# A change to a kernel

A Trainium2 kernel in Tile for eight cores. Each change is traced through the code before it is run; then its result is given, and at the end why.

## The inputs

From the reference program:

~~~python
D_MODEL = 2048
BATCH = 1
SEQ = 256
DEPTH = 1
HEAD_DIM = 128
ROPE_THETA = 10000.0
Q_BLOCK = 128
NEG_INF = -1e30
FOX_HEADS = 6
NSA_HEADS = 4
CMP_LEN = 32
CMP_STRIDE = 16
CMP_HIDDEN = 256
SLC_LEN = 64
SLC_TOPN = 16
WIN = 512
SLC_FORCE = 1e4
DSA_HEADS = 6
DSA_KV_RANK = 256
IDX_HEADS = 16
IDX_DIM = 64
IDX_TOPK_MAX = 256
D_FF = ((8 * D_MODEL + 3 * 256 - 1) // (3 * 256)) * 256
PLE_DIM = 256
ALPHA = (2 * DEPTH) ** 0.25
BETA = (8 * DEPTH) ** -0.25
IN_COLS = sum(w for _, w in SPLITS)
kernel_name = 'hybrid_fox_nsa_dsa_deepnorm'
_drawn_inputs = setup_float32
def setup_float32(seed: int = 0) -> dict:
    key = jax.random.key(0)
    ks = jax.random.split(key, 24)
    L, D = DEPTH, D_MODEL
    cw = CMP_LEN * HEAD_DIM
    def nrm(k, shape, s):
        return jax.random.normal(k, shape, jnp.float32) * s
    return {
        'x': nrm(ks[0], (BATCH, SEQ, D), 1.0),
        'p': nrm(ks[1], (DEPTH, BATCH, SEQ, PLE_DIM), 1.0),
        'w_in': nrm(ks[2], (L, D, IN_COLS), D ** -0.5),
        'fox_f_bias': 3.0 + nrm(ks[3], (L, FOX_HEADS), 0.5),
        'nsa_pe_k': nrm(ks[4], (L, CMP_LEN, HEAD_DIM), 0.1),
        'nsa_pe_v': nrm(ks[5], (L, CMP_LEN, HEAD_DIM), 0.1),
        'nsa_cmp_k1': nrm(ks[6], (L, cw, CMP_HIDDEN), cw ** -0.5),
        'nsa_cmp_k2': nrm(ks[7], (L, CMP_HIDDEN, HEAD_DIM), CMP_HIDDEN ** -0.5),
        'nsa_cmp_v1': nrm(ks[8], (L, cw, CMP_HIDDEN), cw ** -0.5),
        'nsa_cmp_v2': nrm(ks[9], (L, CMP_HIDDEN, HEAD_DIM), CMP_HIDDEN ** -0.5),
        'dsa_kv_norm': 1.0 + nrm(ks[10], (L, DSA_KV_RANK), 0.02),
        'dsa_kv_up': nrm(ks[11], (L, DSA_KV_RANK, 2 * HEAD_DIM), DSA_KV_RANK ** -0.5),
        'w_br_fox': nrm(ks[12], (L, FOX_HEADS * HEAD_DIM, D), (FOX_HEADS * HEAD_DIM) ** -0.5),
        'w_br_nsa': nrm(ks[13], (L, NSA_HEADS * HEAD_DIM, D), (NSA_HEADS * HEAD_DIM) ** -0.5),
        'w_br_dsa': nrm(ks[14], (L, DSA_HEADS * HEAD_DIM, D), (DSA_HEADS * HEAD_DIM) ** -0.5),
        'w_out': nrm(ks[15], (L, D, D), BETA * D ** -0.5),
        'ln1_g': 1.0 + nrm(ks[16], (L, D), 0.02),
        'ln1_b': nrm(ks[17], (L, D), 0.02),
        'w_ffn_in': nrm(ks[18], (L, D, 2 * D_FF), BETA * D ** -0.5),
        'w_ffn_out': nrm(ks[19], (L, D_FF, D), BETA * D_FF ** -0.5),
        'ln2_g': 1.0 + nrm(ks[20], (L, D), 0.02),
        'ln2_b': nrm(ks[21], (L, D), 0.02),
        'w_ple_in': nrm(ks[22], (L, PLE_DIM, D), BETA * PLE_DIM ** -0.5),
        'w_ple_gate': nrm(ks[23], (L, D, D), D ** -0.5),
    }
def setup_float32(seed=0):
    import zlib
    import numpy as np
    out = dict(_drawn_inputs(seed))
    spreads = {}
    factors = {'nsa_pe_k': 8.0,
     'nsa_pe_v': 7.818,
     'nsa_cmp_k1': 3.347,
     'nsa_cmp_k2': 3.238,
     'dsa_kv_norm': 8.0,
     'ln1_g': 8.341,
     'ln1_b': 8.123,
     'ln2_g': 8.657,
     'ln2_b': 8.327,
     'fox_f_bias': 3.867}
    for name, (base, spread) in spreads.items():
        noise = np.random.default_rng([zlib.crc32(name.encode()), seed]).standard_normal(out[name].shape)
        drawn = base * np.exp(spread * noise) if base else spread * noise
        out[name] = jnp.asarray(drawn.astype(out[name].dtype))
    for name, factor in factors.items():
        out[name] = (out[name] * factor).astype(out[name].dtype)
    return out
def setup_inputs():
    return {k: jnp.asarray(v).astype(jnp.bfloat16) for k, v in setup_float32(0).items()}
~~~

## The kernel

This version passes the check below. Parts that the changes do not touch are left out, as marked.

~~~python
import numpy as np
import ml_dtypes
import concourse.bass as bass
from concourse import mybir
BF = mybir.dt.bfloat16
F32 = mybir.dt.float32
I32 = mybir.dt.int32
ALU = mybir.AluOpType
ACT = mybir.ActivationFunctionType
AX = mybir.AxisListType
ALL8 = ("core_a", "core_b", "hbm")
NEG = -1e30
ALPHA = 2.0 ** 0.25
S = 256
D = 2048
FF = 704
# ... lines 17 to 28 left out
def _rope(pos, dim):
# ... lines 30 to 34 left out
    cc = np.concatenate([c, c] * reps, 0)
    ss = np.concatenate([-s, s] * reps, 0)
    return cc.astype(np.float32), ss.astype(np.float32)
def _consts():
    bf = np.zeros((128, 1700), np.float32)
    off = {}
# ... lines 41 to 45 left out
        off[name] = (pos, n)
# ... lines 47 to 121 left out
def kernel(tc, ins, outs):
    nc = tc.nc
    out = outs[0]
    pid = nc.sync.partition_id()
    vpid = nc.vector.partition_id()
    cb, off, ccb, cf, ccf, cg = _consts()
# ... lines 128 to 131 left out
    d_ccf = nc.inline_tensor(ccf, name="c_coref32")
    d_slots = nc.inline_tensor(SLOTS, name="c_slots")
    V, A, T, G, SP = nc.vector, nc.scalar, nc.tensor, nc.gpsimd, nc.sync
    with tc.sbuf_pool(name="sb", bufs=1) as sb, tc.psum_pool(name="ps", bufs=8) as ps:
        def sbt(shape, dt, name, tag=None):
            return sb.tile(shape, dt, name=name, tag=tag or name)
        def pst(shape, dt, name):
            return ps.tile(shape, dt, name=name, tag="b")
        bufE = sbt([128, 4128], BF, "bufE")
        e2 = bufE[:, 0:4096].rearrange("p (r j t) -> p r j t", r=8, j=2)
        xT = sbt([128, 16, 256], BF, "xT")
        iq = sbt([128, 8, 32], F32, "iq")
        hs = sbt([64, 8, 15], BF, "hs")
        v1 = sbt([128, 8, 2, 128], BF, "v1")
        q1 = sbt([128, 8, 2, 32], BF, "q1")
# ... lines 147 to 153 left out
        rs = [bufB[:, 2048 * a:2048 * a + 2048].rearrange("p (r j t) -> p r j t", r=8, j=2) for a in range(2)]
        h2all = [bufA[:, 2048 * a:2048 * a + 2048].rearrange("p (r m t) -> p r m t", r=8, m=2) for a in range(2)]
        oal = [xT[:, 8 * a:8 * a + 8, :] for a in range(2)]
# ... lines 157 to 164 stand in the diff
                chain.append(i)
            return i
        cbt = sbt([128, cb.shape[1]], BF, "cbt")
        cft = sbt([128, cf.shape[1]], F32, "cft")
        cgt = sbt([128, cg.shape[1]], BF, "cgt")
        cfx = sbt([128, 432], F32, "cfx")
        flx = sbt([128, 2, 96], F32, "flx")
        xt = sbt([128, 2, D], BF, "xt", tag="xtok")
        xv = ins["x"][0].rearrange("(t p) d -> p t d", p=128)
        win = ins["w_in"][0].rearrange("(k p) c -> p k c", p=128)
        wik = sbt([128, 16, 80], BF, "wik")
        wiq = sbt([128, 2, 16, 128], BF, "wiq", tag="WC")
        wp2 = sbt([128, 16, 256], BF, "wp2", tag="WB")
        wp1 = sbt([128, 16, 256], BF, "wp1", tag="WA")
        wg = [sbt([128, 16, 256], BF, f"wg{b}") for b in range(3)]
        ccbt = sbt([128, 336], BF, "ccbt")
        ccft = sbt([128, 129], F32, "ccft")
# ... lines 182 to 184 left out
        kvg = sbt([128, 2], BF, "kvg")
        kup = sbt([128, 2, 256], BF, "kup")
        fb = sbt([6, 1], BF, "fb")
# ... lines 188 to 192 left out
        wfi = sbt([128, 16, 2, FF], BF, "wfi")
        ET = mybir.EngineType
        MS = tc.manual_schedule(engines={ET.PE, ET.DVE, ET.Activation, ET.SP, ET.Pool})
        with tc.collective(replica_groups=[list(range(8))], shared_outs=shared, sems=22) as cc, MS:
            sems = list(cc.sems)
            def bcast(sem, dst, src, repeat=None, rearrange=None):
                kw = dict(repeat=repeat) if repeat else dict(rearrange=rearrange)
                return cc.remote_dma_broadcast_einops(dst, src, remote_sem=sem, **kw)
            def C(name, p=128):
                o, n = off[name]
                return cbt[0:p, o:o + n]
# ... lines 204 to 210 left out
            A.dma_start(out=xt[:, :, 1024:1536], in_=xv[:, :, 1024:1536])
            A.dma_start(out=xt[:, :, 1536:2048], in_=xv[:, :, 1536:2048])
            A.dma_start(out=wik[:], in_=win[:, :, 5650:5730])
            A.dma_start(out=cbt[:, 128:], in_=d_cb[:, 128:])
            col = [SP.value_load(d_slots[bass.ds(pid, 1), j:j + 1], min_val=0, max_val=11874 - 256) for j in range(4)]
            for h in range(2):
                load(wiq[:, 0, 8 * h:8 * h + 8], win[:, 8 * h:8 * h + 8, bass.ds(col[0], 128)], 0)
# ... lines 218 to 224 stand in the diff
            load(pe[0:32, :], ins["nsa_pe_k"][0], 0)
            load(pe[32:64, :], ins["nsa_pe_v"][0], 0)
            load(kvg[:], ins["dsa_kv_norm"][0].rearrange("(k p) -> p k", p=128), 0)
            load(kup[:], ins["dsa_kv_up"][0].rearrange("(k p) c -> p k c", p=128), 0)
            load(cgt[:], d_cg[:, :], 0)
            for h in range(2):
                load(wiq[:, 1, 8 * h:8 * h + 8], win[:, 8 * h:8 * h + 8, bass.ds(col[3], 128)])
# ... lines 232 to 239 left out
            load(w2[32:64], ins["nsa_cmp_v2"][0].rearrange("(r p) d -> p r d", p=32), 0)
            load_wg(1)
            load_wg(2)
            for i, n in enumerate(["ln1_g", "ln1_b", "ln2_g", "ln2_b"]):
                load(lnr[16 * i:16 * i + 16, :], ins[n][0].rearrange("(k p) -> k p", p=128), 0)
            load(xo[:], xv[:, :, bass.ds(pid * 256, 256)], 0)
            load(pt[:], ins["p"][0, 0].rearrange("(t p) c -> p t c", p=128), 0)
# ... lines 247 to 302 stand in the diff
            gw = pst([128, 4], F32, "gw")
            for hh in range(4):
                T.matmul(gw[32 * hh:32 * hh + 32, :], ziq[64:80, :], cfx[64:80, 416 + 4 * hh:420 + 4 * hh], start=True, stop=True, tile_position=(64, 32 * hh))
# ... lines 306 to 310 left out
            V.tensor_tensor(ikr[:], ikt[:, 0, :], ikt[:, 1, :], ALU.add)
            gws = sbt([128, 4], F32, "gws")
            V.tensor_copy(gws[:], gw[:])
            zk = sbt([128, 2, 256], BF, "zk")
            i_k = 0
# ... lines 316 to 321 stand in the diff
            iqt = sbt([128, 2, 8, 32], F32, "iqt")
            V.tensor_tensor(iqt[:, 0], iq[:], ccft[:, 64:96].unsqueeze(1).broadcast_to([128, 8, 32]), ALU.mult)
# ... lines 324 to 332 stand in the diff
                lo = 64 * hf
                for u in range(2):
                    T.matmul(ip[:, u, :], iqr[lo:lo + 64, 4 * u:4 * u + 4, :], ikr[lo:lo + 64, :], start=True, stop=True, tile_position=(lo, 0))
# ... lines 336 to 352 stand in the diff
            scw = sbt([32, 256], F32, "scw")
            V.tensor_tensor(scw[:], scp[:], ccbt[0:32, 0:256], ALU.add)
            def topk():
                m8 = sbt([32, 8], F32, "m8")
                for _ in range(8):
                    V.max(m8[:], scw[:])
# ... lines 359 to 361 left out
                V.tensor_scalar(scw[:], scw[:], -2.0e38, NEG, ALU.is_gt, ALU.mult)
                yield
                V.tensor_tensor(drhs[0:32, :], scw[:], ccbt[0:32, 0:256], ALU.add)
                yield
            tk_it = topk()
# ... lines 367 to 398 stand in the diff
                for kt in range(16):
                    T.matmul(zpv[:, t, :], xT[:, kt, t * 128:(t + 1) * 128], wiq[:, 1, kt, :], start=(kt == 0), stop=(kt == 15))
            A.copy(zv[:], zpv[:])
            i_v = bcast(sems[3], v1[:], zv[:], repeat="R p t f -> S p R t f")
            kt1 = scr[:, 0:1024].rearrange("p (c a b) -> p c a b", c=2, a=2)
            kt0 = scr[:, 1024:1536].rearrange("p (a b) -> p a b", a=2)
            tk()
# ... lines 406 to 448 stand in the diff
            T.matmul(qrp[:], C("perm128"), q1r, start=True, stop=True)
            kdr = sbt([128, 256], BF, "kdr")
            tk()
            V.tensor_tensor(kdr[:].rearrange("p (t k) -> p t k", t=2), kt0[:, 0, :].rearrange("p (t k) -> p t k", t=2), rb[:], ALU.mult)
            qt = sbt([128, 2, 10, 32], F32, "qt")
            tk()
# ... lines 455 to 465 left out
            cc.wait_inc(sems[3], i_v, acquire=[v1[:]])
# ... lines 467 to 480 left out
            fa = sbt([6, 2, 256], F32, "fa")
# ... lines 482 to 504 left out
            def strans(pe_, P, n, name, ev):
                tp = pst([128, n, 2, P], BF, name + "tp")
                for i in range(n):
                    for kt in range(2):
                        T.transpose(tp[:, i, kt, :], pe_[:, i, kt * 128:(kt + 1) * 128], C("ident", P)[:, 0:P])
                pT = sbt([128, n, 2, P], BF, name + "pT")
                ev(pT[:], tp[:])
                return pT
            tk()
# ... lines 514 to 523 stand in the diff
                T.matmul(ds_[:, i, :], qr[:, 3 * i:3 * i + 3, :], kdr[:], start=False, stop=True)
            nmD = smax(ds_, 96, 2, "ds")
            pD, smD = sexp(ds_, nmD, 96, 2, "ds")
# ... lines 527 to 544 left out
            A.activation(hx[:, 2], hx[:, 1], ACT.Tanh, scale=0.7978845608028654)
            V.reciprocal(smD[:], smD[:])
            snorm(pD, smD, 2)
            hsnd = sbt([64, 15], BF, "hsnd")
            V.scalar_tensor_tensor(hsnd[:], hx[:, 2], 1.0, hx[:, 0], ALU.add, ALU.mult)
# ... lines 550 to 556 stand in the diff
            oT = sbt([128, 16, 32], BF, "oT")
            od = pst([128, 2, 96], F32, "od")
            for i in range(2):
                for kt in range(2):
                    T.matmul(od[:, i, :], vd[:, kt, :], pTd[:, i, kt, :], start=(kt == 0), stop=(kt == 1))
            A.copy(oT[:, 10:16, :].rearrange("p h q -> p (h q)"), od[:].rearrange("p a b -> p (a b)"))
            i_d = bcast(sems[5], oD, oT[:, 10:16, :], repeat="R p h q -> S p R h q")
# ... lines 564 to 569 left out
            i_f = bcast(sems[6], oF, oT[:, 0:6, :], repeat="R p h q -> S p R h q")
            cc.wait_inc(sems[4], i_h, acquire=[hs[:]])
# ... lines 572 to 582 left out
            T.matmul(kcr[:], C("perm128"), kcs[:], start=True, stop=True)
            kct = sbt([128, 2, 15], F32, "kct")
            V.tensor_tensor(kct[:, 0, :], kcs[:], cgt[:, 512:527], ALU.mult)
            V.tensor_tensor(kct[:, 1, :], kcr[:], cgt[:, 527:542], ALU.mult)
            kcc = sbt([128, 15], BF, "kcc")
            V.tensor_tensor(kcc[:], kct[:, 0, :], kct[:, 1, :], ALU.add)
# ... lines 589 to 594 stand in the diff
            csm = sbt([128, 1], F32, "csm")
            A.activation(cpe[:], csc[:], ACT.Exp, bias=cnm[:], accum_out=csm[:])
            V.reciprocal(csm[:], csm[:])
            V.tensor_scalar(cpe[:], cpe[:], csm[:], gsg[:, 0:1], ALU.mult, ALU.mult)
            ctp = pst([15, 128], BF, "ctp")
            T.transpose(ctp[:], cpe[:], C("ident"))
            cpT = sbt([15, 128], BF, "cpT")
            V.tensor_copy(cpT[:], ctp[:])
            on = pst([128, 128], F32, "on")
            for i in range(2):
# ... lines 605 to 613 stand in the diff
            for n, o, cnt in [("w_br_dsa", 10, 6), ("w_br_fox", 0, 6), ("w_br_nsa", 6, 4)]:
                v = ins[n][0].rearrange("(h p) c -> p h c", p=128)
                for h in range(0, cnt, cnt // 2):
                    load(wbr[:, o + h:o + h + cnt // 2], v[:, h:h + cnt // 2])
            wo = sbt([128, 16, 256], BF, "wo", tag="WA")
            wov = ins["w_out"][0].rearrange("(k p) c -> p k c", p=128)
            for i in range(4):
                load(wo[:, 4 * i:4 * i + 4], wov[:, 4 * i:4 * i + 4])
            wfiv = ins["w_ffn_in"][0].rearrange("(k p) c -> p k c", p=128)
# ... lines 623 to 629 stand in the diff
            wfo = [t[:, i] for t in (wfA, wfB, wfC) for i in range(2)]
            G.memset(wfC[64:128, 1, :], 0.0)
            for k in range(6):
                n = 128 if k < 5 else 64
                for hh in range(2):
                    load(wfo[k][0:n, hh * 1024:hh * 1024 + 1024], ins["w_ffn_out"][0, k * 128:k * 128 + n, hh * 1024:hh * 1024 + 1024])
            wpg = sbt([128, 16, 256], BF, "wpg", tag="wg0")
# ... lines 637 to 643 left out
            lno = sbt([128, 4, 2], F32, "lno")
            V.tensor_copy(lno[:], lnc[:, :, bass.ds(vpid * 2, 2)])
            cc.wait_inc(sems[5], i_d, acquire=[oD])
            cc.wait_inc(sems[6], i_f, acquire=[oF])
            cc.wait_inc(sems[7], i_n, acquire=[oN])
# ... lines 649 to 652 left out
            for a in range(2):
                for b, o_, lo, cnt in ((2, oD, 10, 6), (0, oF, 0, 6), (1, oN, 6, 4)):
# ... lines 655 to 662 left out
                    if b == 1:
                        V.tensor_tensor(mb[:, a], mx[:, a], mt_[:, a], ALU.add)
                        i_m[a] = bcast(sems[8 + a], mall[a], mb[:, a], repeat="R p m t -> S p R m t")
# ... lines 666 to 685 left out
            for a in range(2):
                cc.wait_inc(sems[8 + a], i_m[a], acquire=[mall[a]])
            onesf = sbt([8, 128], F32, "onesf", tag="drhs")
            G.memset(onesf[:], 1.0)
            hb = sbt([128, 2, 2, 128], BF, "hb", tag="zs0")
            def ln_send(h, gi, a, dst, sem, ext, nm, defer=False):
                hsd = sbt([128, 2, 130], BF, f"hsd{a}", tag=("fxp", "nsp")[a])
                n = 130 if ext else 128
                if ext:
                    V.tensor_copy(hsd[:, :, 128], lno[:, gi, :])
                    V.tensor_copy(hsd[:, :, 129], lno[:, gi + 1, :])
                for m in range(2):
                    V.tensor_scalar(hsd[:, m, 0:128], h[:, m, :], lno[:, gi, m:m + 1], None, ALU.mult)
                i1 = bcast(sems[sem], dst, hsd[:, :, 0:n], repeat="R p m t -> S p R m t")
                if defer:
                    return i1, None
                return i1, ln_stat_send(h, a, sem, nm)
            def ln_stat_send(h, a, sem, nm):
                A.copy(hb[:, 0], h)
                A.activation(hb[:, 1], h, ACT.Square)
                sp_ = pst([1, 2, 128], F32, "sp_")
                for m in range(2):
                    T.matmul(sp_[:], C("ones")[:, 0:1], hb[:, :, m, :], start=(m == 0), stop=(m == 1))
                ss = sbt([1, 256], F32, f"ss{a}", tag=("zik", "iqr")[a])
                V.tensor_copy(ss[:], sp_[:].rearrange("p a b -> p (a b)"))
                return bcast(sems[sem + 2], st[nm][:], ss[:], repeat="R p f -> S (R p) f")
            hp1 = sbt([128, 2, 2, 128], F32, "hp1", tag="iqt")
            i_l = []
            for a in range(2):
                op_ = pst([128, 2, 128], F32, "op_")
                for m in range(2):
                    for kt in range(16):
                        T.matmul(op_[:, m, :], wo[:, kt, m * 128:(m + 1) * 128], mall[a][:, kt // 2, kt % 2, :], start=(kt == 0), stop=(kt == 15))
                V.scalar_tensor_tensor(hp1[:, a], op_[:], 0.5, ax[:, a], ALU.mult, ALU.add)
# ... lines 720 to 726 stand in the diff
            ah = sbt([128, 2, 2, 128], F32, "ah", tag="cft")
            ag = sbt([128, 2, 2], F32, "ag")
            V.tensor_scalar(ag[:], lno[:, 0:2, :], ALPHA, None, ALU.mult)
            def ln1_stats(a):
                cc.wait_inc(sems[12 + a], i_l[a][1], acquire=[st[a][:]])
                sp_ = pst([128, 2, 128], F32, "stp")
                T.matmul(sp_[:], onesf[:], st[a][:].rearrange("p (a b) -> p a b", a=2), start=True, stop=True)
                V.tensor_scalar(mu1[:, a], sp_[:, 0, :], 1.0 / D, None, ALU.mult)
                V.tensor_tensor(rs1[:, a], mu1[:, a], mu1[:, a], ALU.mult)
                V.scalar_tensor_tensor(rs1[:, a], sp_[:, 1, :], 1.0 / D, rs1[:, a], ALU.mult, ALU.subtract)
                A.activation(rs1[:, a], rs1[:, a], ACT.Sqrt, bias=eps6[:, 1:2])
                V.reciprocal(rs1[:, a], rs1[:, a])
# ... lines 739 to 744 left out
            def ffn_in(a, i):
                n = 130 if a == 0 else 128
                p = pst([128, 2, 130], F32, "fp")
                if i < 5:
                    for ab in range(2):
                        for kt in range(16):
                            T.matmul(p[:, ab, 0:n], wfi[:, kt, ab, i * 128:(i + 1) * 128], hall[a][:, kt // 2, kt % 2, :], start=(kt == 0), stop=(kt == 15))
                else:
                    for kt in range(16):
                        T.matmul(p[:, 0, 0:n], wft[:, kt], hall[a][:, kt // 2, kt % 2, :], start=(kt == 0), stop=(kt == 15))
                ftmp[a, i] = p
            pend = []
            def ffn_act(a, i):
                p = ftmp.pop((a, i))
                nn = 2 if i < 5 else 1
                if a == 0:
                    V.tensor_copy(cd[:, i, 0:nn], p[:, 0:nn, 128:130])
                    if i == 5:
                        V.tensor_copy(cdx[:], p[64:128, 0, 128:130])
                u = sbt([128, 2, 128], F32, f"u{i % 2}", tag=("ikr", "iqr")[i % 2])
                sa = sbt([128, 128], BF, f"sa{i % 2}")
                mu = mu1[:, a]
                if i < 5:
                    for ab in range(2):
                        V.scalar_tensor_tensor(u[:, ab], mu, cd[:, i, ab, 0:1], p[:, ab, 0:128], ALU.mult, ALU.subtract)
                    V.tensor_tensor(u[:], u[:], rs1[:, a].unsqueeze(1).broadcast_to([128, 2, 128]), ALU.mult)
                    A.activation(sa[:], u[:, 0], ACT.Silu, scale=-1.0, bias=cd[:, i, 0, 1:2])
                else:
                    V.scalar_tensor_tensor(u[:, 0], mu, cd[:, i, 0, 0:1], p[:, 0, 0:128], ALU.mult, ALU.subtract)
                    V.tensor_tensor(u[:, 0], u[:, 0], rs1[:, a], ALU.mult)
                    V.tensor_copy(u[0:64, 1], u[64:128, 0])
                    A.activation(sa[0:64], u[0:64, 0], ACT.Silu, scale=-1.0, bias=cd[0:64, 5, 0, 1:2])
                ffn_flush()
                pend.append((a, i, u, sa))
# ... lines 779 to 785 left out
            def own_h1(a):
                for m in range(2):
                    V.tensor_tensor(ah[:, a, m, :], hp1[:, a, m, :], mu1[:, a], ALU.subtract)
                    V.tensor_tensor(ah[:, a, m, :], ah[:, a, m, :], rs1[:, a], ALU.mult)
                    V.tensor_scalar(ah[:, a, m, :], ah[:, a, m, :], ag[:, 0, m:m + 1], ag[:, 1, m:m + 1], ALU.mult, ALU.add)
            fsd = sbt([128, 2, 16, 128], BF, "fsd", tag="xtok")
            def ffn_out(a):
                for q in range(4):
                    p = pst([128, 4, 128], F32, "fo")
                    for mm in range(4):
                        m = 4 * q + mm
                        for k in range(6):
                            T.matmul(p[:, mm, :], wfo[k][:, m * 128:(m + 1) * 128], act[:, a, k, :], start=(k == 0), stop=(k == 5))
                    (V.tensor_copy if q % 2 == 0 else A.copy)(fsd[:, a, 4 * q:4 * q + 4, :], p[:])
                return bcast(sems[14 + a], rs[a], fsd[:, a].rearrange("p (s j) t -> p s j t", j=2), rearrange="R p S j t -> S p R j t")
# ... lines 801 to 815 stand in the diff
            A.copy(lng[:, :, 32], lnc[:, 3])
            def ple_cd():
# ... lines 818 to 851 stand in the diff
                V.tensor_scalar(res[:, a], prs[a][:].rearrange("p m f -> p (m f)"), c[:, 0:1], c[:, 2:3], ALU.subtract, ALU.mult)
# ... lines 853 to 868 stand in the diff
            ov = out[0].rearrange("(r a i) d -> a r i d", a=2, i=16)
            def emit_out(a, inc):
                cc.wait_inc(sems[20 + a], inc, acquire=[oal[a]])
                SP.dma_start(out=ov[a], in_=oal[a].rearrange("p r c -> p (r c)"))
            i_r = [None, None]
# ... lines 874 to 918 stand in the diff
~~~

## The check

Each version is built for the chip and then run in the instruction-level simulator with its race detector on. The run must end, and the outputs must be finite and agree with the reference within bounds. A version can fail by a data race, a semaphore race, a deadlock, NaN or inf, wrong values, a read of memory that it has not written, or a refusal by the build. The simulator fills memory that was never written with NaN and refuses most reads of bytes that still belong to an earlier tile. Tile gives a tile its slot at its first write; tiles of one tag take their slots in the order in which the code first writes them, while other ready work may be reordered; a deadlock over slots is found when the kernel is built.

## Change 1, to the kernel above

~~~diff
--- before.py
+++ after.py
@@ -157,8 +157,10 @@
         st = [sbt([8, 256], F32, f"st{i}") for i in range(4)]
         shared = [t[:] for t in (bufE, iq, hs, v1, q1, bufA, bufB, xT, *st)]
         chain = []
-        def load(out, in_, depth=3, eng=None):
+        def load(out, in_, depth=3, eng=None, after=None):
             i = (eng or SP).dma_start(out=out, in_=in_)
+            if after is not None:
+                tc.add_manual_dep(i.ins, after.ins.name, mybir.DependencyInfo(mybir.DependencyClass.Sync, mybir.DependencyReason.DATA), reason="load after send")
             if depth:
                 if len(chain) >= depth:
                     tc.add_manual_dep(i.ins, chain[-depth].ins.name, mybir.DependencyInfo(mybir.DependencyClass.Sync, mybir.DependencyReason.DATA), reason="load throttle")
@@ -218,7 +220,57 @@
             for h in range(2):
                 load(wp2[:, 8 * h:8 * h + 8], win[:, 8 * h:8 * h + 8, bass.ds(col[1], 256)], 0)
             load(cft[:], d_cf[:, :], 0)
-            load(ccft[:], d_ccf[bass.ds(pid, 1)].rearrange("o p c -> (o p) c"), 0)
+            zero = sbt([128, 256], BF, "zero")
+            G.memset(zero[:], 0.0)
+            frhs = sbt([128, 256], F32, "frhs")
+            mrhs = sbt([128, 256], BF, "mrhs")
+            drhs = sbt([128, 256], BF, "drhs")
+            one6 = sbt([6, 256], F32, "one6")
+            eps6 = sbt([128, 2], F32, "eps6")
+            G.memset(eps6[:, 0:1], 1e-6)
+            G.memset(eps6[:, 1:2], 1e-5)
+            G.memset(drhs[:], 0.0)
+            G.memset(mrhs[:], 0.0)
+            G.memset(one6[:], 1.0)
+            o_, _ = off["perm64"]
+            G.tensor_copy(cfx[:], cbt[:, o_:o_ + 432])
+            o_, _ = off["foxL0"]
+            G.tensor_copy(flx[:].rearrange("p a b -> p (a b)"), cbt[:, o_:o_ + 192])
+            wup = pst([128, 256], F32, "wup")
+            def warm(n):
+                for _ in range(n):
+                    T.matmul(wup[:], zero[:, 0:128], zero[:], start=True, stop=True)
+            warm(6)
+            for c in range(4):
+                pp = pst([128, 4, 256], BF, "pp")
+                for k in range(4):
+                    for t in range(2):
+                        kt = c * 4 + k
+                        T.transpose(pp[:, k, t * 128:(t + 1) * 128], xt[:, t, kt * 128:(kt + 1) * 128], C("ident"))
+                V.tensor_copy(xT[:, c * 4:c * 4 + 2, :], pp[:, 0:2])
+                A.copy(xT[:, c * 4 + 2:c * 4 + 4, :], pp[:, 2:4])
+                warm(3)
+            def proj(w, m=128):
+                zp = pst([m, 256], F32, "zp")
+                for kt in range(16):
+                    T.matmul(zp[:], w(kt), xT[:, kt, :], start=(kt == 0), stop=(kt == 15))
+                return zp
+            th = sbt([128, 3, 2, 2, 128], BF, "th")
+            def gate(b, m):
+                zp = proj(lambda kt: wg[b][:, kt, m * 128:(m + 1) * 128])
+                for a in range(2):
+                    A.activation(th[:, b, a, m, :].rearrange("p (r i) -> p r i", i=16), zp[:].rearrange("p (r a i) -> p r a i", a=2, i=16)[:, :, a, :], ACT.Tanh, scale=0.5)
+            SC = 128.0 ** -0.5
+            zkp = proj(lambda kt: wik[:, kt, :], 80)
+            zik = sbt([80, 256], F32, "zik")
+            V.tensor_copy(zik[:], zkp[:])
+            ziq = sbt([80, 32], F32, "ziq")
+            V.tensor_copy(ziq[64:80, :], zik[64:80, bass.ds(vpid * 32, 32)])
+            zp = proj(lambda kt: wiq[:, 0, kt, :])
+            zs0 = sbt([128, 8, 32], F32, "zs0")
+            zs0_ev = A.copy(zs0[:].rearrange("p s f -> p (s f)"), zp[:])
+            i_iq = bcast(sems[0], iq[:], zs0[:], rearrange="R p S f -> S p R f")
+            load(ccft[:], d_ccf[bass.ds(pid, 1)].rearrange("o p c -> (o p) c"), 0, after=zs0_ev)
             load(ccbt[:], d_ccb[bass.ds(pid, 1)].rearrange("o p c -> (o p) c"), 0)
             for h in range(4):
                 load(wp1[:, 4 * h:4 * h + 4], win[:, 4 * h:4 * h + 4, bass.ds(col[2], 256)])
@@ -247,56 +299,12 @@
             load(wpi[:], ins["w_ple_in"][0].rearrange("(k p) c -> p k c", p=128), 0)
             for i, n in enumerate(["ln2_g", "ln2_b"]):
                 load(lgb[:, i, :], ins[n][:, bass.ds(pid * 256, 256)].broadcast_to([128, 256]), 0)
-            zero = sbt([128, 256], BF, "zero", tag="zv")
-            G.memset(zero[:], 0.0)
-            frhs = sbt([128, 256], F32, "frhs")
-            mrhs = sbt([128, 256], BF, "mrhs")
-            drhs = sbt([128, 256], BF, "drhs")
-            one6 = sbt([6, 256], F32, "one6")
-            eps6 = sbt([128, 2], F32, "eps6")
-            G.memset(eps6[:, 0:1], 1e-6)
-            G.memset(eps6[:, 1:2], 1e-5)
-            G.memset(drhs[:], 0.0)
-            G.memset(mrhs[:], 0.0)
-            G.memset(one6[:], 1.0)
-            o_, _ = off["perm64"]
-            G.tensor_copy(cfx[:], cbt[:, o_:o_ + 432])
-            o_, _ = off["foxL0"]
-            G.tensor_copy(flx[:].rearrange("p a b -> p (a b)"), cbt[:, o_:o_ + 192])
-            wup = pst([128, 256], F32, "wup")
-            def warm(n):
-                for _ in range(n):
-                    T.matmul(wup[:], zero[:, 0:128], zero[:], start=True, stop=True)
-            warm(9)
-            for c in range(4):
-                pp = pst([128, 4, 256], BF, "pp")
-                for k in range(4):
-                    for t in range(2):
-                        kt = c * 4 + k
-                        T.transpose(pp[:, k, t * 128:(t + 1) * 128], xt[:, t, kt * 128:(kt + 1) * 128], C("ident"))
-                V.tensor_copy(xT[:, c * 4:c * 4 + 2, :], pp[:, 0:2])
-                A.copy(xT[:, c * 4 + 2:c * 4 + 4, :], pp[:, 2:4])
-                warm(4 if c < 3 else 3)
-            def proj(w, m=128):
-                zp = pst([m, 256], F32, "zp")
-                for kt in range(16):
-                    T.matmul(zp[:], w(kt), xT[:, kt, :], start=(kt == 0), stop=(kt == 15))
-                return zp
-            th = sbt([128, 3, 2, 2, 128], BF, "th")
-            def gate(b, m):
-                zp = proj(lambda kt: wg[b][:, kt, m * 128:(m + 1) * 128])
-                for a in range(2):
-                    A.activation(th[:, b, a, m, :].rearrange("p (r i) -> p r i", i=16), zp[:].rearrange("p (r a i) -> p r a i", a=2, i=16)[:, :, a, :], ACT.Tanh, scale=0.5)
-            SC = 128.0 ** -0.5
-            zkp = proj(lambda kt: wik[:, kt, :], 80)
-            zik = sbt([80, 256], F32, "zik")
-            V.tensor_copy(zik[:], zkp[:])
-            ziq = sbt([80, 32], F32, "ziq")
-            V.tensor_copy(ziq[64:80, :], zik[64:80, bass.ds(vpid * 32, 32)])
-            zp = proj(lambda kt: wiq[:, 0, kt, :])
-            zs0 = sbt([128, 8, 32], F32, "zs0")
-            A.copy(zs0[:].rearrange("p s f -> p (s f)"), zp[:])
-            i_iq = bcast(sems[0], iq[:], zs0[:], rearrange="R p S f -> S p R f")
+            fbf = sbt([6, 2], F32, "fbf")
+            kvgf = sbt([128, 2], F32, "kvgf")
+            kupg = sbt([128, 2, 256], BF, "kupg")
+            dgf = sbt([128, 2, 128], F32, "dgf", tag="zik")
+            onesF = sbt([128, 128], F32, "onesF")
+            G.memset(onesF[:], 1.0)
             ikp = pst([128, 2, 256], F32, "ikp")
             T.matmul(ikp[:, 0, :], DUP[0:64], zik[0:64, :], start=True, stop=True)
             T.matmul(ikp[:, 1, :], PDUP[0:64], zik[0:64, :], start=True, stop=True)
@@ -316,6 +324,9 @@
             zp = proj(lambda kt: wp2[:, kt, 0:128])
             A.copy(zk[:, 0], zp[:])
             i_k += bcast(sems[1], e2[:, :, 0, :], zk[:, 0], repeat="R p f -> S p R f")
+            zp = proj(lambda kt: wp2[:, kt, 128:256])
+            A.copy(zk[:, 1], zp[:])
+            i_k += bcast(sems[1], e2[:, :, 1, :], zk[:, 1], repeat="R p f -> S p R f")
             cc.wait_inc(sems[0], i_iq, acquire=[iq[:]])
             iqp = pst([128, 8, 32], F32, "iqp")
             T.matmul(iqp[:], PERM64, iq[:], start=True, stop=True)
@@ -324,9 +335,20 @@
             V.tensor_tensor(iqt[:, 1], iqp[:], ccft[:, 96:128].unsqueeze(1).broadcast_to([128, 8, 32]), ALU.mult)
             iqr = sbt([128, 8, 32], F32, "iqr")
             V.tensor_tensor(iqr[:], iqt[:, 0], iqt[:, 1], ALU.add)
-            zp = proj(lambda kt: wp2[:, kt, 128:256])
-            A.copy(zk[:, 1], zp[:])
-            i_k += bcast(sems[1], e2[:, :, 1, :], zk[:, 1], repeat="R p f -> S p R f")
+            G.tensor_copy(mrhs[0:32, :], ccbt[0:32, 0:256])
+            G.tensor_copy(frhs[0:32, :], ccbt[0:32, 0:256])
+            G.tensor_copy(fbf[:, 0:1], fb[:])
+            G.tensor_scalar(fbf[:, 1:2], fb[:], -1.0, None, ALU.mult)
+            G.tensor_copy(kvgf[:], kvg[:])
+            for k in range(2):
+                G.tensor_scalar(kupg[:, k], kup[:, k], kvgf[:, k:k + 1], None, ALU.mult)
+            zq = sbt([128, 2, 8, 32], BF, "zq")
+            i_q = 0
+            def qproj(j):
+                zp = proj(lambda kt: wp1[:, kt, j * 128:(j + 1) * 128])
+                A.activation(zq[:, j].rearrange("p s f -> p (s f)"), zp[:], ACT.Copy, scale=SC)
+                return bcast(sems[2], q1[:, :, j, :], zq[:, j], rearrange="R p S f -> S p R f")
+            i_q += qproj(0)
             isc = scr[:, 0:1024].rearrange("p (t k) -> p t k", t=4)
             for hf in range(2):
                 ip = pst([128, 2, 256], F32, "ip")
@@ -336,17 +358,16 @@
                 for u in range(2):
                     t = 2 * hf + u
                     V.tensor_scalar(isc[:, t, :], ip[:, u, :], 0.0, gws[:, t:t + 1], ALU.max, ALU.mult)
-            zq = sbt([128, 2, 8, 32], BF, "zq")
-            i_q = 0
-            def qproj(j):
-                zp = proj(lambda kt: wp1[:, kt, j * 128:(j + 1) * 128])
-                A.activation(zq[:, j].rearrange("p s f -> p (s f)"), zp[:], ACT.Copy, scale=SC)
-                return bcast(sems[2], q1[:, :, j, :], zq[:, j], rearrange="R p S f -> S p R f")
-            i_q += qproj(0)
-            pep = pst([128, 64], BF, "pep")
-            T.transpose(pep[:], pe[:], C("ident", 64)[:, 0:64])
-            pes = sbt([128, 2, 32], BF, "pes")
-            A.copy(pes[:].rearrange("p a b -> p (a b)"), pep[:])
+            cc.wait_inc(sems[1], i_k, acquire=[e2])
+            krp2 = pst([128, 2, 256], F32, "krp2")
+            T.matmul(krp2[:], C("perm128"), e2[:, 5:7, 0, :], start=True, stop=True)
+            kdp = pst([128, 256], F32, "kdp")
+            for k in range(2):
+                T.matmul(kdp[:], kupg[:, k, 0:128], e2[:, 4, k, :], start=(k == 0), stop=(k == 1))
+            kds = sbt([128, 256], BF, "kds")
+            A.copy(kds[:], kdp[:])
+            sq = sbt([128, 2, 256], BF, "sq")
+            A.activation(sq[:], e2[:, 4], ACT.Square)
             scp = pst([32, 256], F32, "scp")
             for t in range(4):
                 T.matmul(scp[:], ISEL, isc[:, t, :], start=(t == 0), stop=(t == 3))
@@ -367,32 +388,21 @@
             def tk(n=1):
                 for _ in range(n):
                     next(tk_it, None)
+            krp = pst([128, 256], F32, "krp")
+            T.matmul(krp[:], C("perm128"), kds[:], start=True, stop=True)
             zp1 = proj(lambda kt: wp1[:, kt, 128:256])
-            cc.wait_inc(sems[1], i_k, acquire=[e2])
-            kupg = sbt([128, 2, 256], BF, "kupg")
-            kvgf = sbt([128, 2], F32, "kvgf")
-            A.copy(kvgf[:], kvg[:])
-            for k in range(2):
-                A.activation(kupg[:, k], kup[:, k], ACT.Copy, scale=kvgf[:, k:k + 1])
             A.activation(zq[:, 1].rearrange("p s f -> p (s f)"), zp1[:], ACT.Copy, scale=SC)
             i_q += bcast(sems[2], q1[:, :, 1, :], zq[:, 1], rearrange="R p S f -> S p R f")
-            sq = sbt([128, 2, 256], BF, "sq")
-            A.activation(sq[:], e2[:, 4], ACT.Square)
-            krp2 = pst([128, 2, 256], F32, "krp2")
-            T.matmul(krp2[:], C("perm128"), e2[:, 5:7, 0, :], start=True, stop=True)
-            kdp = pst([128, 256], F32, "kdp")
-            for k in range(2):
-                T.matmul(kdp[:], kupg[:, k, 0:128], e2[:, 4, k, :], start=(k == 0), stop=(k == 1))
-            kds = sbt([128, 256], BF, "kds")
-            A.copy(kds[:], kdp[:])
-            vdp = pst([128, 2, 128], F32, "vdp")
+            pep = pst([128, 64], BF, "pep")
+            T.transpose(pep[:], pe[:], C("ident", 64)[:, 0:64])
+            pes = sbt([128, 2, 32], BF, "pes")
+            A.copy(pes[:].rearrange("p a b -> p (a b)"), pep[:])
             ssp = pst([128, 2], F32, "ssp")
             for t in range(2):
                 for k in range(2):
-                    T.matmul(vdp[:, t, :], e2[:, 4, k, t * 128:(t + 1) * 128], kupg[:, k, 128:256], start=(k == 0), stop=(k == 1))
-            for t in range(2):
-                for k in range(2):
                     T.matmul(ssp[:, t:t + 1], sq[:, k, t * 128:(t + 1) * 128], C("ones")[:, 0:1], start=(k == 0), stop=(k == 1))
+            rr = sbt([128, 2, 2], F32, "rr2")
+            A.activation(rr[:, 0], ssp[:], ACT.Sqrt, bias=eps6[:, 0:1], scale=1.0 / 256.0)
             zv = sbt([128, 2, 128], BF, "zv")
             zpv = pst([128, 2, 128], F32, "zpv")
             for t in range(2):
@@ -406,43 +416,38 @@
             V.tensor_tensor(kt1[:, 0], e2[:, 5:7, 0, :], cgt[:, 0:256].unsqueeze(1).broadcast_to([128, 2, 256]), ALU.mult)
             tk()
             V.tensor_tensor(kt1[:, 1], krp2[:], cgt[:, 256:512].unsqueeze(1).broadcast_to([128, 2, 256]), ALU.mult)
-            krp = pst([128, 256], F32, "krp")
-            T.matmul(krp[:], C("perm128"), kds[:], start=True, stop=True)
-            rr = sbt([128, 2, 2], F32, "rr2")
-            A.activation(rr[:, 0], ssp[:], ACT.Sqrt, bias=eps6[:, 0:1], scale=1.0 / 256.0)
-            tk()
-            V.tensor_tensor(kt0[:, 0, :], kds[:], cgt[:, 0:256], ALU.mult)
+            tk()
+            V.tensor_tensor(kt0[:, 0, :], kdp[:], cgt[:, 0:256], ALU.mult)
+            tk()
+            V.tensor_tensor(kt0[:, 1, :], krp[:], cgt[:, 256:512], ALU.mult)
             tk()
             ksw = sbt([128, 2, 256], BF, "ksw")
             V.tensor_tensor(ksw[:], kt1[:, 0], kt1[:, 1], ALU.add)
             tk()
-            V.tensor_tensor(kt0[:, 1, :], krp[:], cgt[:, 256:512], ALU.mult)
+            V.tensor_tensor(kt0[:, 0, :], kt0[:, 0, :], kt0[:, 1, :], ALU.add)
             tk()
             V.reciprocal(rr[:, 1], rr[:, 0])
             tk()
-            dg = sbt([128, 2, 128], BF, "dg")
             for t in range(2):
-                V.tensor_scalar(dg[:, t], C("ident"), rr[:, 1, t:t + 1], None, ALU.mult)
-            tk()
-            V.tensor_tensor(kt0[:, 0, :], kt0[:, 0, :], kt0[:, 1, :], ALU.add)
+                V.tensor_scalar(dgf[:, t], C("ident"), rr[:, 1, t:t + 1], None, ALU.mult)
+            tk()
+            vdp = pst([128, 2, 128], F32, "vdp")
+            for t in range(2):
+                for k in range(2):
+                    T.matmul(vdp[:, t, :], e2[:, 4, k, t * 128:(t + 1) * 128], kupg[:, k, 128:256], start=(k == 0), stop=(k == 1))
             gate(0, 0)
             vd = sbt([128, 2, 128], BF, "vd")
             for t in range(2):
                 A.activation(vd[:, t], vdp[:, t], ACT.Copy, scale=rr[:, 1, t:t + 1])
             rb = pst([128, 2, 128], F32, "rb")
             for t in range(2):
-                T.matmul(rb[:, t, :], C("ones"), dg[:, t], start=True, stop=True)
+                T.matmul(rb[:, t, :], onesF[:], dgf[:, t], start=True, stop=True)
             vsp = pst([128, 2, 2, 128], BF, "vsp")
             for i in range(2):
                 for kt in range(2):
                     T.transpose(vsp[:, i, kt, :], e2[:, 5 + i, 1, kt * 128:(kt + 1) * 128], C("ident"))
             vsw = sbt([128, 2, 2, 128], BF, "vsw")
             A.copy(vsw[:], vsp[:])
-            A.copy(mrhs[0:32, :], ccbt[0:32, 0:256])
-            A.copy(frhs[0:32, :], ccbt[0:32, 0:256])
-            fbf = sbt([6, 2], F32, "fbf")
-            A.copy(fbf[:, 0:1], fb[:])
-            A.activation(fbf[:, 1:2], fb[:], ACT.Copy, scale=-1.0)
             cc.wait_inc(sems[2], i_q, acquire=[q1[:]])
             qrp = pst([128, 10, 32], F32, "qrp")
             q1r = q1[:, 3:8].rearrange("p r j q -> p (r j) q")
@@ -514,10 +519,10 @@
             nmN = smax(ns_, 128, 2, "ns")
             tk()
             pN, smN = sexp(ns_, nmN, 128, 2, "ns")
+            tk(20)
             V.tensor_tensor(fa[:, 1], fa[:, 1], fa[:, 0], ALU.add)
-            tk()
             V.tensor_tensor_scan(frhs[32:38, :], C("ones", 6)[:, 0:1].broadcast_to([6, 256]), fa[:, 1], 0.0, ALU.mult, ALU.add)
-            tk(9)
+            gate(1, 0)
             ds_ = pst([96, 2, 256], F32, "dsc")
             for i in range(2):
                 T.matmul(ds_[:, i, :], C("rep3"), drhs[:], start=True, stop=False)
@@ -550,7 +555,6 @@
             i_h = bcast(sems[4], hs[:], hsnd[:], repeat="R p f -> S p R f")
             V.reciprocal(smF[:], smF[:])
             snorm(pF, smF, 2)
-            gate(1, 0)
             pTd = strans(pD, 96, 2, "ds", V.tensor_copy)
             pTn = strans(pN, 128, 2, "ns", A.copy)
             pTf = strans(pF, 96, 2, "fx", A.copy)
@@ -589,6 +593,7 @@
             csc = pst([128, 15], F32, "csc")
             T.matmul(csc[:], C("rep4"), ccbt[:, 256:271], start=True, stop=False)
             T.matmul(csc[:], qr[:, 6:10, :], kcc[:], start=False, stop=True)
+            gate(1, 1)
             cnm = sbt([128, 1], F32, "cnm")
             V.tensor_reduce(cnm[:], csc[:], AX.X, ALU.max, negate=True)
             cpe = sbt([128, 15], BF, "cpe")
@@ -605,9 +610,8 @@
                 for kt in range(2):
                     T.matmul(on[:], vsw[:, i, kt, :], pTn[:, i, kt, :], start=(i == 0 and kt == 0), stop=False)
             T.matmul(on[:], vc[:], cpT[:], start=False, stop=True)
-            V.tensor_copy(oT[:, 6:10, :].rearrange("p h q -> p (h q)"), on[:])
+            oN_ev = V.tensor_copy(oT[:, 6:10, :].rearrange("p h q -> p (h q)"), on[:])
             i_n = bcast(sems[7], oN, oT[:, 6:10, :], repeat="R p h q -> S p R h q")
-            gate(1, 1)
             gate(2, 0)
             gate(2, 1)
             wbr = sbt([128, 16, 256], BF, "wbr", tag="WB")
@@ -623,7 +627,7 @@
             for lo, hi, step in ((0, 256, 4), (256, 704, 2)):
                 for ab in range(2):
                     for k in range(0, 16, step):
-                        load(wfi[:, k:k + step, ab, lo:hi], wfiv[:, k:k + step, bass.ds(pid * FF + ab * 5632 + lo, hi - lo)])
+                        load(wfi[:, k:k + step, ab, lo:hi], wfiv[:, k:k + step, bass.ds(pid * FF + ab * 5632 + lo, hi - lo)], after=oN_ev if (lo, ab, k) == (0, 0, 0) else None)
             wfA = sbt([128, 2, D], BF, "wfA", tag="WC")
             wfB = sbt([128, 2, D], BF, "wfB", tag="wg1")
             wfC = sbt([128, 2, D], BF, "wfC", tag="wg2")
@@ -720,7 +724,6 @@
                 i_l.append([ln_send(hp1[:, a], 0, a, hall[a], 10 + a, a == 0, a, True)[0], None])
                 if a == 1:
                     i_l[0][1] = ln_stat_send(hp1[:, 0], 0, 10, 0)
-            i_l[1][1] = ln_stat_send(hp1[:, 1], 1, 10 + 1, 1)
             mu1 = sbt([128, 2, 128], F32, "mu1", tag="cgt")
             tg = sbt([128, 2, 256], F32, "tg", tag="cfx")
             rs1 = sbt([128, 2, 128], F32, "rs1", tag="kupg")
@@ -801,15 +804,26 @@
             hp2 = sbt([128, 2, 2, 128], F32, "hp2", tag="th")
             identf = sbt([128, 128], F32, "identf", tag="frhs")
             A.copy(identf[:], C("ident"))
-            i_2 = [None, None]
-            def ln2(a, defer):
+            agh = sbt([128, 2, 2, 128], F32, "agh", tag="v1")
+            ngh = sbt([128, 2], F32, "ngh")
+            V.tensor_scalar(ngh[:], lno[:, 2, :], -1.0, None, ALU.mult)
+            def pre_h2(a):
+                for m in range(2):
+                    V.tensor_scalar(agh[:, a, m], ah[:, a, m], lno[:, 2, m:m + 1], None, ALU.mult)
+            rsp = [None, None]
+            def ln2(a):
                 cc.wait_inc(sems[14 + a], i_r[a], acquire=[rs[a]])
-                p = pst([128, 2, 128], F32, "rsum")
+                p = rsp[a] = pst([128, 2, 128], F32, "rsum")
                 for r in range(8):
                     T.matmul(p[:], C("ident"), rs[a][:, r], start=(r == 0), stop=(r == 7))
+                hsd = sbt([128, 2, 130], BF, f"hsd{a}", tag=("fxp", "nsp")[a])
+                for m in range(2):
+                    V.scalar_tensor_tensor(hsd[:, m, 0:128], p[:, m], ngh[:, m:m + 1], agh[:, a, m], ALU.mult, ALU.add)
+                i_2[a][0] = bcast(sems[16 + a], h2all[a], hsd[:, :, 0:128], repeat="R p m t -> S p R m t")
                 V.tensor_tensor(hp2[:, a], ah[:, a], p[:], ALU.subtract)
-                i_2[a] = ln_send(hp2[:, a], 2, a, h2all[a], 16 + a, False, 2 + a, defer)
-            cdr = sbt([1, 2, 256], F32, "cdr", tag="qt")
+            i_2 = [[None, None], [None, None]]
+            cdb = sbt([128, 2, 256], F32, "cdb", tag="qt")
+            cdr = [sbt([1, 256], F32, f"cdr{x}", tag=("scw", "one6")[x]) for x in range(2)]
             lng = sbt([128, 16, 33], BF, "lng", tag="sq")
             G.memset(lng[:], 0.0)
             A.copy(lng[:, :, 0], lnc[:, 2])
@@ -818,34 +832,37 @@
                 p = pst([33, 256], F32, "cdp")
                 for kt in range(16):
                     T.matmul(p[:], lng[:, kt, :], wpg[:, kt, :], start=(kt == 0), stop=(kt == 15))
-                V.tensor_copy(cdr[:, 0], p[0:1, :])
-                V.tensor_copy(cdr[:, 1], p[32:33, :])
+                A.copy(cdr[0][:], p[0:1, :])
+                A.copy(cdr[1][:], p[32:33, :])
+            def ple_cd2():
+                p = pst([128, 2, 256], F32, "cdp2")
+                for x in range(2):
+                    T.matmul(p[:, x], onesf[0:1, :], cdr[x][:], start=True, stop=True)
+                A.copy(cdb[:], p[:])
             res = sbt([128, 2, 256], F32, "res", tag="mt_")
-            row = sbt([1, 2, 2, 128], F32, "row", tag="fa")
-            colst = sbt([128, 2, 4], F32, "colst")
+            wrk = sbt([128, 2, 256], F32, "wrk", tag="fa")
+            colst = sbt([128, 2, 6], F32, "colst")
             prs = [None, None]
             def ln2_stats(a):
+                i_2[a][1] = ln_stat_send(hp2[:, a], a, 16 + a, 2 + a)
                 pr = prs[a] = pst([128, 2, 128], F32, "pr")
                 for m in range(2):
                     T.matmul(pr[:, m, :], hp2[:, a, m, :], identf[:], start=True, stop=True)
+            def ln2_stats2(a):
                 cc.wait_inc(sems[18 + a], i_2[a][1], acquire=[st[2 + a][:]])
                 stt = st[2 + a]
                 pc = pst([128, 2], F32, "pc")
                 for x in range(2):
                     T.matmul(pc[:, x:x + 1], stt[:, 128 * x:128 * x + 128], onesf[:, 0:1], start=True, stop=True)
-                prow = pst([1, 256], F32, "prow")
-                T.matmul(prow[:], onesf[:, 0:1], stt[:], start=True, stop=True)
                 c = colst[:, a]
-                rw = row[:, a]
                 V.tensor_scalar(c[:, 0:1], pc[:, 0:1], 1.0 / D, None, ALU.mult)
-                V.tensor_scalar(rw[:, 0], prow[:, 0:128], -1.0 / D, None, ALU.mult)
                 V.tensor_tensor(c[:, 1:2], c[:, 0:1], c[:, 0:1], ALU.mult)
-                V.tensor_tensor(rw[:, 1], rw[:, 0], rw[:, 0], ALU.mult)
                 V.scalar_tensor_tensor(c[:, 1:2], pc[:, 1:2], 1.0 / D, c[:, 1:2], ALU.mult, ALU.subtract)
-                V.scalar_tensor_tensor(rw[:, 1], prow[:, 128:256], 1.0 / D, rw[:, 1], ALU.mult, ALU.subtract)
                 A.activation(c[:, 1:2], c[:, 1:2], ACT.Sqrt, bias=eps6[:, 1:2])
-                A.activation(rw[:, 1], rw[:, 1], ACT.Sqrt, bias=eps6[0:1, 1:2])
+                V.tensor_scalar(c[:, 4:5], c[:, 0:1], -1.0, None, ALU.mult)
+                V.tensor_scalar(wrk[:, a], cdb[:, 0], c[:, 4:5], None, ALU.mult)
                 V.reciprocal(c[:, 2:3], c[:, 1:2])
+                V.scalar_tensor_tensor(wrk[:, a], cdb[:, 1], c[:, 1:2], wrk[:, a], ALU.mult, ALU.add)
                 V.tensor_scalar(c[:, 3:4], c[:, 2:3], 0.5, None, ALU.mult)
             def ln2_res(a):
                 c = colst[:, a]
@@ -853,16 +870,16 @@
                 V.tensor_tensor(res[:, a], res[:, a], lgb[:, 0], ALU.mult)
                 V.tensor_tensor(res[:, a], res[:, a], lgb[:, 1], ALU.add)
                 V.tensor_tensor(res[:, a], res[:, a], ple[:, a], ALU.add)
+            osd = sbt([128, 2, 256], BF, "osd", tag="zk")
+            pgs = [None, None]
+            def ple_mm(a):
                 cc.wait_inc(sems[16 + a], i_2[a][0], acquire=[h2all[a]])
-            osd = sbt([128, 2, 256], BF, "osd", tag="zk")
+                p = pgs[a] = pst([128, 256], F32, "pg")
+                for kt in range(16):
+                    T.matmul(p[:], h2all[a][:, kt // 2, kt % 2, :], wpg[:, kt, :], start=(kt == 0), stop=(kt == 15))
             def ple_out(a):
-                p = pst([128, 256], F32, "pg")
-                for kt in range(16):
-                    T.matmul(p[:], h2all[a][:, kt // 2, kt % 2, :], wpg[:, kt, :], start=(kt == 0), stop=False)
-                rw = row[:, a]
-                T.matmul(p[:], rw[:, 0], cdr[:, 0], start=False, stop=False)
-                T.matmul(p[:], rw[:, 1], cdr[:, 1], start=False, stop=True)
-                A.activation(tg[:, a], p[:], ACT.Tanh, scale=colst[:, a, 3:4])
+                V.tensor_tensor(wrk[:, a], wrk[:, a], pgs[a][:], ALU.add)
+                A.activation(tg[:, a], wrk[:, a], ACT.Tanh, scale=colst[:, a, 3:4])
                 V.tensor_tensor(tg[:, a], tg[:, a], ple[:, a], ALU.mult)
                 V.tensor_tensor(osd[:, a], tg[:, a], res[:, a], ALU.add)
                 return bcast(sems[20 + a], oal[a], osd[:, a], repeat="R p c -> S p R c")
@@ -874,45 +891,58 @@
             for a in range(2):
                 cc.wait_inc(sems[10 + a], i_l[a][0], acquire=[hall[a]])
             ffn_in(0, 0)
+            i_l[1][1] = ln_stat_send(hp1[:, 1], 1, 10 + 1, 1)
+            ffn_in(0, 1)
             ln1_stats(0)
-            ffn_in(0, 1)
             ffn_act(0, 0)
             ffn_in(0, 2)
-            ln1_stats(1)
             ffn_act(0, 1)
             V.tensor_copy(wft[:, :, 0], wfi[:, :, 0, 640:704])
             V.tensor_copy(wft[:, :, 1], wfi[:, :, 1, 640:704])
-            for i in range(2, 6):
-                if i > 2:
-                    ffn_in(0, i)
-                ffn_act(0, i)
+            ffn_in(0, 3)
+            ffn_act(0, 2)
+            ln1_stats(1)
+            ffn_act(0, 3)
+            ffn_in(0, 4)
+            ffn_act(0, 4)
+            ffn_in(0, 5)
+            ffn_act(0, 5)
             ffn_flush()
             ffn_in(1, 0)
+            ffn_in(1, 1)
             i_r[0] = ffn_out(0)
             ffn_act(1, 0)
             own_h1(0)
-            ffn_in(1, 1)
             ffn_act(1, 1)
+            pre_h2(0)
             ffn_in(1, 2)
             ffn_act(1, 2)
-            ln2(0, True)
             ffn_in(1, 3)
+            ln2(0)
             ffn_act(1, 3)
-            i_2[0] = (i_2[0][0], ln_stat_send(hp2[:, 0], 0, 16, 2))
             ffn_in(1, 4)
+            ln2_stats(0)
             ffn_act(1, 4)
-            ln2_stats(0)
+            ple_cd()
+            own_h1(1)
             ffn_in(1, 5)
             ffn_act(1, 5)
+            ln2_stats2(0)
+            ple_cd2()
             ffn_flush()
+            ple_mm(0)
+            i_r[1] = ffn_out(1)
+            pre_h2(1)
             ln2_res(0)
-            own_h1(1)
-            ple_cd()
             i_o0 = ple_out(0)
-            i_r[1] = ffn_out(1)
             emit_out(0, i_o0)
-            ln2(1, False)
+            warm(8)
+            ln2(1)
+            warm(4)
             ln2_stats(1)
+            warm(6)
+            ln2_stats2(1)
+            ple_mm(1)
             ln2_res(1)
             i_o1 = ple_out(1)
             emit_out(1, i_o1)
~~~

### Trace

1. The diff, hunk by hunk.
 - `load` gains `after`, one Sync edge.
 - The preamble (memsets, `cfx`, `flx`, `warm`, transposes, `proj`, `gate`, `zik`, `ziq`, `zs0`, sems[0]) moves ahead of `load(ccft...)`. `zero` loses tag zv, and `ccft` is loaded after `zs0_ev`.
 - The old preamble goes; `fbf`, `kvgf`, `kupg`, `dgf` (tag zik) and `onesF` appear.
 - The second `wp2` projection moves ahead of the sems[0] wait.
 - Small copies move to GpSimd; `qproj(0)` moves.
 - The sems[1] wait, `krp2`, `kdp` and `sq` move ahead of `scp`.
 - `krp`, `pep` and `rr` move.
 - `kt0` reads `kdp`, `dgf` replaces `dg`, and `vdp` moves.
 - `tk(20)` appears; `gate(1,0)` and `gate(1,1)` move.
 - `oN_ev` gates the first `wfi` load.
 - `ln_stat_send(hp1[:,1])` moves into the FFN.
 - The tail gets `agh` (tag v1), `ngh`, `cdb` (tag qt), a split `cdr` (tags scw, one6), `wrk` (tag fa), a wider `colst`, and `ple_cd2`, `ln2_stats2` and `ple_mm`.
 - The call sequence at the end is new.

2. `after` edges. `zs0_ev` is `A.copy(zs0..., zp)`, which needs `xT` and `wiq[:, 0]`. `wiq[:, 0]` is loaded on SP before `ccft`, and `xt` and `wik` come at or before the ACT DMAs. Does anything before `zs0_ev` need `ccft`? The printed preamble reads `cbt`, `xt`, `wik` and `wiq` only. So SP stalls briefly and no cycle forms. The second edge, on `oN_ev`, makes the `wfi` loads wait for a copy whose inputs were all loaded earlier on SP. No cycle there either.

3. GpSimd operands. `mrhs`, `frhs`, `fbf`, `kvgf` and `kupg` read `ccbt`, `fb`, `kvg` and `kup`, all SBUF; the Trainium skill's PSUM page forbids GpSimd any PSUM operand, and none is one here. `kvgf` is fp32 [128,1] per `k` and is written just before use. Closed.

4. Early K path. `i_k` collects two broadcasts on sems[1] before `cc.wait_inc(sems[1], i_k, acquire=[e2])`, so the count is the same sum as before. The wait still follows both sends on each core, and no core's K send needs a Q send. `kdp` now lives until `kt0[:, 0, :]` reads it; each VectorE instruction there has one PSUM input.

5. `dgf` shares tag zik: `zik` is 256 x 4 = 1024 bytes, `dgf` is 2 x 128 x 4 = 1024. The last printed readers of `zik` are the `ikp` matmuls and the `ziq` copy, before the first `dgf` write. `onesF` is memset ahead of the `rb` matmuls, and both operands are fp32.

6. Is PSUM exhausted, since `warm(8)`, `warm(4)` and `warm(6)` near the end keep `wup` live through the kernel? Around the K path the live set is `wup`, `krp2`, `kdp`, `krp` and one of `zp1`/`pep`/`ssp`/`zpv`: five of eight. In the tail, `wup`, `prs[0]`, `pgs[0]` and one `fo`: four, plus at most an overlap. The attention section has left-out lines and cannot be counted fully; the printed part shows no overflow.

7. `tk(20)` comes before the `ds_` matmuls that read `drhs`, as `tk(9)` did. `tk` uses `next(tk_it, None)`, so surplus steps are harmless, and `drhs[0:32]` is written no later than before.

8. FFN order. `ln_stat_send(hp1[:, 1], ...)` now follows `ffn_in(0, 0)`, which needs `hall`, sent earlier by every core, and the `wfi` loads. `ln1_stats(1)` waits on sems[13] after that send. `ffn_in`/`ffn_act` pairs run i = 0, 1, 2, ..., 5 for both halves; every `ftmp.pop` follows its store, and `wft` is filled before `ffn_in(0, 5)`.

9. `agh` in the slot of `v1`: 2048 bytes in 4096. `v1` was acquired with all increments of sems[3], so remote writes into it have landed. Whether the collective touches its shared tiles again at exit is not shown; this stays possible but unproven.

10. LN2 algebra. `hsd` = p·(−g) + g·ah = g·(ah − p), which is g·`hp2`. `wrk` = −mean·`cdb[:,0]` + std·`cdb[:,1]`, then `pgs` is added and tanh uses 0.5/std. This matches the removed rank-one matmuls in value.

11. Who writes `cdb` before it is read? `cdb = sbt([128, 2, 256], F32, "cdb", tag="qt")` only names the tile. The sole writer is in `ple_cd2`: `A.copy(cdb[:], p[:])`. The readers are in `ln2_stats2`: `V.tensor_scalar(wrk[:, a], cdb[:, 0], c[:, 4:5], None, ALU.mult)` and the following `V.scalar_tensor_tensor(wrk[:, a], cdb[:, 1], ...)`.

12. The calls, run by hand:
 - `ple_cd()` after `ffn_act(1, 4)` fills `cdr[0]` and `cdr[1]`.
 - `own_h1(1)`, `ffn_in(1, 5)`, `ffn_act(1, 5)`.
 - `ln2_stats2(0)`: waits on sems[18], computes `c[:, 0:1]`, and reads `cdb[:, 0]` and `cdb[:, 1]`.
 - `ple_cd2()`: only now writes `cdb`.
 The functions emit when called, so the a=0 reads are traced before the tile's first write. Does dependency tracking rescue it? A read traced first yields no edge from a later write; at most the later write waits for the read. Does the loop over `a` hide it? No: `ln2_stats2(1)` comes later and is fine, but a = 0 reads 2048 bytes per partition that no `cdb` write has filled. Could an earlier `cdb` write stand in left-out lines? The name is created in this hunk, and the only gap between there and the calls printed out of sight sits in `ln2_res` and the `sbt` neighbours, whose surrounding text shows no such write.

13. Those bytes belong to tag qt, whose earlier tile is `qt`. `cdb` has no slot of its own until its first write, so the read is of a tile never written. If it were let through, the values would be stale `qt` data or NaN in `wrk[:, 0]`, then `tg` and the output.

14. The remaining tail closes. `cdr` rows (1024 bytes) fit scw and one6, `onesf[0:1, :]` against `cdr[x]` is a K=1 matmul on partition 0, and `ple_mm(0)` waits on sems[16] first.

15. Weighing. The `v1` reuse is only possible; the read of `cdb` ahead of `ple_cd2()` is certain on every schedule and every core. The forecast is a refusal of a read of never-written memory, in the a=0 half of LN2. A build that stops on a tile without a slot would be the less likely form.

Verdict before the run: it reads memory that it has not written, or goes out of bounds (chance of passing: 3 in 100).

### Result

The version read memory that it had not written, or went out of bounds.

~~~text
concourse.bass_interp.WorkerFailure: Worker process crashed during simulation: 3 (exit code 1), 5 (exit code 1), 6 (exit code 1), 8 (exit code 1)
Worker 3 raised RuntimeError: Attempt to read data for sbuf tensor cdb_1245 (id: 140) accessed memory that's potentially conflicting with
- qt_607 (line 137, id: 78)
(The other workers' errors are in this exception's `raised`, and on stderr.)
~~~

## Trying a fix

Step 12 of the trace found this: `cdb_1245` is the unwritten `cdb` that `ln2_stats2(0)` reads in worker 3, and `qt_607` is the earlier tile of tag qt whose bytes it still meets. The repair must place the `ple_cd2()` write ahead of that call.

~~~diff
--- before.py
+++ after.py
@@ -928,6 +928,6 @@
             ffn_in(1, 5)
             ffn_act(1, 5)
+            ple_cd2()
             ln2_stats2(0)
-            ple_cd2()
             ffn_flush()
             ple_mm(0)
~~~

`ple_cd()` has already filled both `cdr` rows, so `ple_cd2()` can write all of `cdb` and take the qt slot, 2048 bytes in 2560, before either half reads it. Its one PSUM bank joins `wup` and `prs[0]`, far below eight, and it waits on nothing that `ln2_stats2(0)` supplies. What remains is a later fault hidden by the crash, such as the reuse of `v1` by `agh`; that weighs little. Chance of passing: 88 in 100.

The patched version passed the check.

The run confirms the order: with `ple_cd2()` called first, both halves of LN2 read a written `cdb`. The patched version was not run on a chip. The patch cures the fault and keeps all that the change set out to do. The printed tail shows no other tile read ahead of its first write.

## Why change 1 failed

A tile has a slot and valid bytes only from its first write, and tracking follows the order in which the calls emit instructions, so a read emitted first gets no edge from a later write. That the read of an earlier tile's bytes is refused is the checker's rule, and the message shows it applied. Before the change `ple_cd()` filled `cdr` ahead of `ple_out(0)`, its first reader, so the old code had no such read. On a chip the two `wrk` instructions for a=0 would take whatever the bytes held, leftover `qt` data or other contents, into the tanh and the output.

The trace in hindsight. Steps 11 to 13 decided it. One remark in step 12 is false: there is no gap in `ln2_res` or around the `sbt` call, because every line from that call to the last call of the kernel is printed, and none of them writes `cdb` ahead of `ln2_stats2(0)`. Step 2 is wrong to say that the inputs behind `oN_ev` were all loaded on SP: `xt[:, :, 1024:2048]`, `wik` and `cbt[:, 128:]` are loaded by `A.dma_start`. Those loads are also issued before the `wfi` loads, so the edge still closes no cycle through them. Step 6's PSUM count covered the printed lines and left the attention section open; the patched version passes with that allocation unchanged. Step 9's doubt about `agh` over `v1` is not confirmed: the patched version keeps that reuse and passes, which settles nothing about a chip.

To carry over. When emitting helpers are split or their calls are reordered, list for each tile concerned its first writer and first reader in the order of the calls, for the first value of the loop index as well as the later ones.
